# A change to a kernel

A Trainium2 kernel in raw Bass. Each change is traced through the code before it is run; then its result is given, and at the end why.

## The inputs

From the reference program:

~~~python
D_MODEL = 1024
BATCH = 1
SEQ = 512
DEPTH = 2
GRID_W = 64
CTX_LEN = 256
N_MIXERS = 3
RMS_EPS = 1e-6
CONV_WIDTH = 3
HGRN_HEADS = 8
HGRN_HEAD_DIM = D_MODEL // HGRN_HEADS
HGRN_CHUNK = 32
S5_GROUP = 16
S5_GROUPS = D_MODEL // S5_GROUP
S5_STATE = 64
S5_MIN_STEP = 1e-3
S5_MAX_STEP = 1e-1
S5_CLIP = 1e-4
PEER_HEADS = 8
PEER_NKEYS = 128
PEER_EXPERTS = PEER_NKEYS * PEER_NKEYS
PEER_QDIM = 256
PEER_HALF = PEER_QDIM // 2
PEER_TOPK = 16
PEER_BLOCK = 128
PEER_V_SCALE = 0.5
kernel_name = 'hybrid_conv_hgrn2_s5_peer_dit'
_drawn_inputs = setup_inputs
def setup_inputs(seed: int = 0) -> dict:
    key = jax.random.key(seed)
    ks = iter(jax.random.split(key, 40))
    nrm = lambda shape, scale: scale * jax.random.normal(next(ks), shape, jnp.float32)
    n_a, n_b, n_c = (_n_layers_of(kk) for kk in range(N_MIXERS))
    D = D_MODEL
    inv = D ** -0.5
    G, P, GC = S5_GROUPS, S5_STATE, S5_GROUP
    lam_im0 = math.pi * jnp.arange(P, dtype=jnp.float32)
    return {
        'x': nrm((BATCH, SEQ, D), 1.0),
        'c': nrm((BATCH, D), 1.0),
        'ctx': nrm((BATCH, CTX_LEN, D), 1.0),
        'c_ctx': nrm((D,), 1.0),
        'ada_w': nrm((DEPTH, D, 6 * D), 0.5 * inv),
        'ada_b': nrm((DEPTH, 6 * D), 0.02),
        'norm1_g': 1.0 + nrm((DEPTH, D), 0.02),
        'norm2_g': 1.0 + nrm((DEPTH, D), 0.02),
        'conv_w_in': nrm((n_a, D, 3 * D), inv),
        'conv_k': nrm((n_a, CONV_WIDTH, D), CONV_WIDTH ** -0.5),
        'conv_w_out': nrm((n_a, D, D), inv),
        'hgrn_w_in': nrm((n_b, D, 5 * D), inv),
        'hgrn_lb': nrm((DEPTH, 2, D), 0.1),
        'hgrn_norm_g': 1.0 + nrm((n_b, D), 0.02),
        'hgrn_w_out': nrm((n_b, D, D), inv),
        's5_lambda_re': -0.5 + nrm((n_c, 2, G, P), 0.01),
        's5_lambda_im': lam_im0 + nrm((n_c, 2, G, P), 0.01),
        's5_log_step': jax.random.uniform(next(ks), (n_c, 2, G), jnp.float32, math.log(S5_MIN_STEP), math.log(S5_MAX_STEP)),
        's5_b_re': nrm((n_c, G, P, GC), (2 * GC) ** -0.5),
        's5_b_im': nrm((n_c, G, P, GC), (2 * GC) ** -0.5),
        's5_c_re': nrm((n_c, 2, G, GC, P), (2 * P) ** -0.5),
        's5_c_im': nrm((n_c, 2, G, GC, P), (2 * P) ** -0.5),
        's5_d': nrm((n_c, D), 1.0),
        's5_w_glu': nrm((n_c, D, 2 * D), inv),
        'peer_w_q': nrm((DEPTH, D, PEER_HEADS * PEER_QDIM), inv),
        'peer_keys': nrm((DEPTH, PEER_HEADS, 2, PEER_NKEYS, PEER_HALF), PEER_HALF ** -0.5),
        'peer_u': nrm((DEPTH, PEER_EXPERTS, D), inv),
        'peer_v': nrm((DEPTH, PEER_EXPERTS, D), PEER_V_SCALE),
        'final_g': 1.0 + nrm((D,), 0.02),
    }
def setup_inputs(seed=0):
    import zlib
    import numpy as np
    out = dict(_drawn_inputs(seed))
    spreads = {}
    factors = {'ctx': 8.0,
     'c_ctx': 8.0,
     'norm1_g': 2.881,
     'norm2_g': 26.456,
     'hgrn_lb': 8.0,
     'hgrn_norm_g': 42.514,
     'final_g': 2.717}
    for name, (base, spread) in spreads.items():
        noise = np.random.default_rng([zlib.crc32(name.encode()), seed]).standard_normal(out[name].shape)
        drawn = base * np.exp(spread * noise) if base else spread * noise
        out[name] = __import__('jax').numpy.asarray(drawn.astype(out[name].dtype))
    for name, factor in factors.items():
        out[name] = (out[name] * factor).astype(out[name].dtype)
    return out
~~~

## The kernel

This version passes the check below. Parts that the changes do not touch are left out, as marked.

~~~python
from contextlib import ExitStack
import concourse.bass as bass
from concourse import mybir
from concourse.alu_op_type import AluOpType as ALU
ACT = mybir.ActivationFunctionType
AX = mybir.AxisListType
F32 = mybir.dt.float32
F32R = mybir.dt.float32r
BF16 = mybir.dt.bfloat16
U32 = mybir.dt.uint32
P = 128
D = 1024
KC = D // P
SEQ, CTX = 512, 256
TOK = SEQ + CTX
GRID_W = 64
HEADS = 8
TOPK = 16
NKEYS = 128
LISTS = 2 * HEADS
CHUNK = 32
XCH = SEQ // CHUNK
CCH = CTX // CHUNK
NCH = XCH + CCH
EPS = 1e-6
LOWEST = -3.0e38
RAW = 4
SPLIT = 2
STAGE_T = 32
QUAD = 4
# ... lines 31 to 37 stand in the diff
class Trunk:
    def __init__(self, nc, ctx, a):
        self.nc, self.a = nc, a
        def sb(name, shape, dt=F32):
            return ctx.enter_context(nc.sbuf_tensor(name, shape, dt))
        def sem(name):
            return ctx.enter_context(nc.semaphore(name))
        self.own = []
        self.own_ctx = ExitStack()
        self.xT = sb("xT", [P, KC, TOK])
        self.h_hi = sb("h_hi", [P, KC, SEQ], F32R)
        self.h_lo = sb("h_lo", [P, KC, SEQ], F32R)
        self.hc_hi = self.hc_lo = None
        self.raw = sb("w_raw", [P, RAW, D])
        self.w_hi = sb("w_hi", [P, SPLIT, D], F32R)
        self.w_lo = sb("w_lo", [P, SPLIT, D], F32R)
        self.ident = sb("ident", [P, P])
        self.ones = sb("ones", [P, P])
        self.iota = sb("iota", [P, P])
        self.eps = sb("eps", [P, 1])
        self.mod = sb("mod", [P, 2, 2, 48])
        self.gs = sb("gs", [P, 2, 2, 2, KC])
        self.gains = sb("gains", [P, 6, KC])
        self.lb = sb("lb", [P, 2, 2, KC])
        self.psum = ctx.enter_context(nc.psum_tensor("psum", [P, 8, 512], F32))
        self.raw_in = [sem(f"raw_in{i}") for i in range(RAW)]
        self.raw_at = [0] * RAW
        self.rows_in = [sem(f"rows_in{i}") for i in range(max(UBUF, *VBUF))]
        self.rows_at = [0] * len(self.rows_in)
        self.hi_done = sem("w_hi_done")
        self.lo_done = sem("w_lo_done")
        self.tile_done = sem("tile_product_done")
        self.acc_free = [sem(f"acc_free{x}") for x in range(2)]
# ... lines 71 to 76 stand in the diff
    def retire(self):
        with self.nc.Block() as block:
            @block.gpsimd
            def _(pool):
                for s in self.own:
                    pool.sem_clear(s)
        self.own = []
# ... lines 84 to 113 stand in the diff
                pe.matmul(out, wh, lo[:, k], start=False, stop=False)
                last = pe.matmul(out, wl, hi[:, k], start=False, stop=(k == KC - 1))
        if ks[-1] == KC - 1:
            last.then_inc(self.tile_done, 1)
    def wait_product(self, eng, i):
        eng.wait_ge(self.tile_done, i + (self.tiles + SPLIT + 1))
    def acc(self, s, tokens):
        return self.psum[:, self.wide * s:self.wide * s + self.wide, :].rearrange("p b n -> p (b n)")[:, 0:tokens]
    def count_rows(self, n, slots):
        for x in range(slots):
            self.rows_at[x] += 16 * len(range(x, n, slots))
    def end_stage(self, n, n_raw):
        self.tiles += n
        for s in range(n_raw):
            self.raw_at[s] += 16 * n // n_raw
def norm_scales(t, dve, layer, done):
# ... lines 130 to 134 left out
def stage_setup(t):
    nc, a = t.nc, t.a
    with ExitStack() as ctx:
        sb = lambda n, s, d=F32: ctx.enter_context(nc.sbuf_tensor(n, s, d))
# ... lines 139 to 145 left out
        row = sb("mod_row", [2, 6 * D])
# ... lines 147 to 152 left out
        N = 6 * D // 512
        with nc.Block() as block:
# ... lines 155 to 180 left out
            def _(act):
# ... lines 182 to 185 left out
                with act.Fori(0, N // 2) as q:
                    for s in range(2):
                        act.wait_ge(row_mm, q * 2 + (3 + s + 1))
                        act.activation(row[:, bass.ds(q * 1024 + s * 512, 512)], t.psum[0:2, s, :],
                                       ACT.Copy).then_inc(row_out, 1)
            @block.tensor
            def _(pe):
                pe.sem_inc(row_mm, 3)
                pe.sem_inc(row_out, 2)
                pe.sem_inc(t.lo_done, RAW)
                pe.sem_inc(t.tile_done, SPLIT)
# ... lines 197 to 213 left out
            def _(dve):
# ... lines 215 to 217 left out
                dve.tensor_tensor(lbr[:], lbr[:], lbm[:].unsqueeze(1).to_broadcast([P, 2, 2, KC]),
                                  ALU.subtract).then_inc(lb_step, 1)
# ... lines 220 to 229 left out
                dve.tensor_tensor(t.lb[:, 0], lbs[:], lbr[:, 0], ALU.subtract).then_inc(lb_step, 1)
# ... lines 231 to 239 left out
def stage_norm(t, layer, n, tokens):
# ... lines 241 to 245 left out
    with ExitStack() as ctx:
        sb = lambda nm, s, d=F32: ctx.enter_context(nc.sbuf_tensor(nm + tag, s, d))
# ... lines 248 to 254 left out
        xn_done, hi_done, lo_done = (t.sem(s + tag) for s in ("xn_", "hi_", "lo_"))
# ... lines 256 to 258 left out
        with nc.Block() as block:
            @block.scalar
            def _(act):
# ... lines 262 to 266 left out
                act.activation(rs[:], t.acc(0, tokens), ACT.Sqrt, bias=t.eps[:],
                               scale=1.0 / D).then_inc(root, 1)
                if final:
                    return
                for k in range(KC):
                    act.wait_ge(xn_done, len(segs) * (k + 1))
                    for t0, w, c in segs:
                        act.activation(h_hi[c][:, k], xn[:, k % 3, t0:t0 + w], ACT.Identity,
                                       bias=shift(k, c)).then_inc(hi_done, 1)
# ... lines 276 to 284 left out
            def _(dve):
# ... lines 286 to 299 left out
                def scaled(k):
                    if k >= 3:
                        dve.wait_ge(lo_done, len(segs) * (k - 2))
# ... lines 303 to 308 left out
                for k in range(KC):
                    if k + 2 < KC:
                        scaled(k + 2)
                    dve.wait_ge(hi_done, len(segs) * (k + 1))
                    for t0, w, c in segs:
                        dve.scalar_tensor_tensor(out=h_lo[c][:, k], in0=xn[:, k % 3, t0:t0 + w],
                                                 scalar=shift(k, c), in1=h_hi[c][:, k].bitcast(F32),
                                                 op0=ALU.add, op1=ALU.subtract).then_inc(lo_done, 1)
                dve.wait_ge(lo_done, len(segs) * KC)
# ... lines 318 to 326 left out
def stage_conv(t, y_hi, y_lo):
# ... lines 328 to 332 left out
    ADA = 48 * BODY // n
    with ExitStack() as ctx:
        sb = lambda nm, s, d=F32: ctx.enter_context(nc.sbuf_tensor(nm, s, d))
# ... lines 336 to 340 left out
        cond = sb("cond_rows", [P, 2, D])
        aw = sb("ada_rows", [P, ADA_SLOTS, D])
        product = sb("ada_product", [P, D])
        dots = sb("ada_dots", [P, 2, ADA])
        bias = sb("ada_bias1", [P, 2, 48])
        cond_in, cond_done, ada_done, mod_done = (t.sem("ada1_" + x) for x in ("cond_in", "cond", "dots", "mod"))
# ... lines 347 to 351 left out
        with nc.Block() as block:
            @block.sync
            def _(sp):
# ... lines 355 to 357 left out
                with sp.Fori(0, n // BODY) as q:
                    for i in range(BODY):
                        t.load(sp, t.a["conv_w_in"][bass.ds(q * BODY + i, 1)].rearrange("a p n -> p (a n)"),
                               q * BODY + i, i % RAW, RAW, None)
# ... lines 362 to 366 left out
            def _(pool):
                with pool.Fori(0, n // BODY) as q:
                    for i in range(BODY):
                        t.lo(pool, q * BODY + i, i % RAW, i % SPLIT)
            @block.tensor
            def _(pe):
                with pe.Fori(0, n // BODY) as q:
                    for i in range(BODY):
                        t.product(pe, q * BODY + i, i % SPLIT, t.moving(T))
            @block.scalar
            def _(act):
                def evac(q, i):
                    m = i // 3
                    c = q * (BODY // 3) + m
                    if i % 3 == 0:
                        t.wait_product(act, q * BODY + i)
                        act.wait_ge(z_done, c + 1)
                        act.activation(gc[:], t.acc(i % SPLIT, T), ACT.Copy).then_inc(gc_done, 1)
                        act.wait_ge(gc_done, c + 1)
                        act.sem_inc(t.acc_free[i % SPLIT], 1)
                    if i % 3 == 2:
                        act.wait_ge(y_done, c + 1)
                        act.activation(y_hi[:, bass.ds(c, 1), :].rearrange("p a n -> p (a n)"), y[:],
                                       ACT.Copy).then_inc(yhi_done, 1)
                act.wait_ge(cond_in, 16)
                act.activation(cond[:], cond[:], ACT.Silu).then_inc(cond_done, 1)
                with act.Fori(0, n // BODY) as q:
                    for i in range(BODY):
                        t.hi(act, q * BODY + i, i % RAW, i % SPLIT, q * (BODY // RAW) + i // RAW)
# ... lines 396 to 399 left out
            def _(dve):
# ... lines 401 to 405 left out
                def ada(q, j):
# ... lines 407 to 410 left out
                    for c in range(2):
                        dve.tensor_tensor_reduce(row if c else product[:], row, cond[:, c], 1.0, 0.0, ALU.mult,
                                                 ALU.add, dots[:, c, j:j + 1]).then_inc(ada_done, 1)
                with dve.Fori(0, n // BODY) as q:
                    for m in range(BODY // 3):
# ... lines 416 to 446 left out
                        dve.tensor_tensor(y_lo[:, bass.ds(c, 1), :].rearrange("p a n -> p (a n)"), y[:],
                                          y_hi[:, bass.ds(c, 1), :].rearrange("p a n -> p (a n)").bitcast(F32),
                                          ALU.subtract).then_inc(ylo_done, 1)
# ... lines 450 to 452 left out
                    dve.tensor_tensor(t.mod[:, 1, :, bass.ds(q * ADA, ADA)], dots[:],
# ... lines 454 to 459 left out
        t.end_stage(n, RAW)
def stage_mix_out(t, layer, w_name, tokens, moving):
    nc = t.nc
    segs = [(0, SEQ, 0)] + ([(SEQ, CTX, 1)] if tokens == TOK else [])
    with ExitStack() as ctx:
        tmp = ctx.enter_context(nc.sbuf_tensor(f"mix{layer}", [P, 2, tokens], F32))
        copied, added = t.sem(f"mix_copied{layer}"), t.sem(f"mix_added{layer}")
        with nc.Block() as block:
            @block.sync
            def _(sp):
                for i in range(KC):
                    t.load(sp, t.a[w_name][i], i, i % RAW, RAW, None)
            @block.gpsimd
            def _(pool):
                for i in range(KC):
                    t.lo(pool, i, i % RAW, i % SPLIT)
            @block.tensor
            def _(pe):
                for i in range(KC):
                    t.product(pe, i, i % SPLIT, moving)
            @block.scalar
            def _(act):
                def evac(i):
# ... lines 483 to 485 left out
                    act.activation(tmp[:, i % 2], t.acc(i % SPLIT, tokens),
                                   ACT.Copy).then_inc(copied, 1)
                    act.wait_ge(copied, i + 1)
                    act.sem_inc(t.acc_free[i % SPLIT], 1)
                for i in range(KC):
                    t.hi(act, i, i % RAW, i % SPLIT, i // RAW)
# ... lines 492 to 504 left out
        t.end_stage(KC, RAW)
def stage_rank(t, layer, tokens, top, top_i, h_tok):
# ... lines 507 to 510 left out
    with ExitStack() as ctx:
        sb = lambda nm, s, d=F32: ctx.enter_context(nc.sbuf_tensor(nm + tag, s, d))
        keys = sb("keys", [P, LISTS, NKEYS])
        qT = sb("qT", [P, 2, tokens])
        sc = sb("sc", [P, 2, blocks, NKEYS])
# ... lines 516 to 524 left out
        with nc.Block() as block:
            @block.sync
            def _(sp):
                sp.dma_start(keys[:], t.a["peer_keys"][layer]).then_inc(k_in, 16)
                with sp.Fori(0, n // BODY) as q:
                    for i in range(BODY):
                        t.load(sp, t.a[f"peer_w_q{layer}"][bass.ds(q * BODY + i, 1)].rearrange(
                            "a p n -> p (a n)"), q * BODY + i, i % RAW, RAW, None)
            @block.gpsimd
            def _(pool):
                with pool.Fori(0, n // BODY) as q:
                    for i in range(BODY):
                        t.lo(pool, q * BODY + i, i % RAW, i % SPLIT)
            @block.tensor
            def _(pe):
# ... lines 540 to 557 left out
                t.product(pe, 0, 0, t.moving(tokens))
                turn_h(pe)
                with pe.Fori(0, n // BODY - 1) as q:
                    for i in range(BODY):
                        t.product(pe, q * BODY + (i + 1), (i + 1) % SPLIT, t.moving(tokens))
                        scores(q * BODY + i, i)
                for i in range(n - BODY, n):
                    if i + 1 < n:
                        t.product(pe, i + 1, (i + 1) % SPLIT, t.moving(tokens))
                    scores(i, i)
            @block.scalar
            def _(act):
                act.sem_inc(s_done, 1)
                act.sem_inc(taken, 2)
                def query(c, i):
                    t.wait_product(act, c)
                    act.wait_ge(s_mm, c + 1)
                    act.activation(qT[:, i % 2], t.acc(i % SPLIT, tokens),
                                   ACT.Copy).then_inc(q_done, 1)
                    act.wait_ge(q_done, c + 1)
                    act.sem_inc(t.acc_free[i % SPLIT], 1)
                def score(c, i):
                    act.wait_ge(s_mm, c + 3)
                    act.wait_ge(taken, c + 1)
                    for h in range(0, blocks, 4):
                        m = min(4, blocks - h)
                        last = act.activation(sc[:, i % 2, h:h + m], t.psum[:, 4 + h // 4, 0:m * P].rearrange(
                            "p (b k) -> p b k", k=P), ACT.Copy)
# ... lines 586 to 589 left out
                for i in range(SPLIT):
                    t.hi(act, i, i % RAW, i % SPLIT, 0)
                for s in range(S):
                    act.wait_ge(h_turned, s + 1)
                    act.activation(h_tok[:, s], t.psum[:, 6:8, :].rearrange("p b n -> p (b n)"),
                                   ACT.Copy).then_inc(h_tok_done, 1)
                with act.Fori(0, n // BODY - 1) as q:
                    for i in range(BODY):
                        c = q * BODY + i
                        query(c, i)
                        t.hi(act, c + SPLIT, (i + SPLIT) % RAW, i % SPLIT, q + (i + SPLIT) // RAW)
                        score(c, i)
                for i in range(n - BODY, n):
                    query(i, i)
                    if i + SPLIT < n:
                        t.hi(act, i + SPLIT, (i + SPLIT) % RAW, i % SPLIT, (i + SPLIT) // RAW)
                    score(i, i)
            @block.vector
            def _(dve):
                for s in range(S):
                    t0 = tokens - (S - s) * P
                    hi, lo = (t.hc_hi, t.hc_lo) if t0 >= SEQ else (t.h_hi, t.h_lo)
                    at = slice(t0 % SEQ, t0 % SEQ + P)
                    dve.tensor_tensor(h_sum[:, s], hi[:, :, at].bitcast(F32), lo[:, :, at].bitcast(F32),
# ... lines 614 to 641 left out
                        dve.tensor_copy(dst(top_i), i8[:, s].rearrange("p b a k -> p b (a k)")).then_inc(taken_v, 1)
                        dve.wait_ge(taken_v, c * 2 + 2)
                        dve.sem_inc(taken, 1)
        t.end_stage(n, RAW)
def stage_gates(t, layer, tokens, top, top_i, h_tok, idx, weight, g_dram, act_dram):
    nc = t.nc
    S = SPARSE[layer]
    blocks = tokens // P
    dense = blocks - S
    Td = dense * P
    lead = LEAD[layer]
    per = (NKEYS - lead) // dense
    GB = P // 4
    gap = per * KC // GB
    assert lead + dense * per == NKEYS and per * KC == gap * GB
# ... lines 657 to 663 stand in the diff
    with ExitStack() as ctx:
        sb = lambda nm, s, d=F32: ctx.enter_context(nc.sbuf_tensor(nm + tag, s, d))
        cand = sb("cand", [P, HEADS, K, K])
        pick = cand
        best = sb("best", [P, HEADS, K])
        pos = sb("pos", [P, HEADS, K], U32)
        half_u = sb("half_u", [P, 2, HEADS * K], U32)
        half = sb("half", [P, 2, HEADS * K])
        topf = sb("topf", [P, LISTS, K])
        sel = sb("sel", [P, 4, HEADS * K])
        ex = sb("ex", [P, HEADS, K])
        den = sb("den", [P, HEADS])
        gate_T = sb("gate_T", [P, 2, 2, P])
        eq_i = sb("eq_i", [P, EQ, 4, P], F32R)
        eq_j = sb("eq_j", [P, EQ, 4, P], BF16)
        oj = sb("oj", [P, OJ, 2, 4, P], F32R)
        stage = sb("stage", [P, 2, NKEYS, STAGE_T])
# ... lines 681 to 686 stand in the diff
        dv, ex_in, ex_done, h_ready = (t.sem(x + tag) for x in ("dv", "ex_in", "ex_done", "h_ready"))
        sel_ready, sel_T, oh_ready, oj_ready = (t.sem(x + tag) for x in ("sel_ready", "sel_T", "oh_ready", "oj_ready"))
        g_mm, g_cp = (t.sem(x + tag) for x in ("g_mm", "g_cp"))
        stored = [t.sem(f"stored{x}{tag}") for x in range(2)]
        idx_done, u_used, pre_gelu = (t.sem(x + tag) for x in ("idx_done", "u_used", "pre_gelu"))
        u_in, u_at = t.rows_in, list(t.rows_at)
        END = NKEYS * KC
        def start(b):
            return (lead + b * per) * KC
        def at(g):
            return start(g // GB) + g % GB * gap + gap // 2
        group_at = {at(g): g for g in range(dense * GB)}
        turn_at = {start(b) - 12: b for b in range(dense)}
        order = [(lead * KC // 2, True, 0), (lead * KC - 14, False, 0)]
        for b in range(1, max(dense, S)):
            order += [(start(b - 1) + per * KC // 3 * 2 // (2 if b < dense else 1), True, b)] if b < S else []
            order += [(start(b) - 16, False, b)] if b < dense else []
        def dots_by(p):
            p0 = lead * KC // 2 + 16
            return max(0, min(dots, dots * (p - p0) // (END - 16 - p0)))
        turn_h = [next(p for p in range(END) if dots_by(p) >= P * s) for s in range(1, S)]
        def on_pool(c):
            return c < lead or c % 2
        with nc.Block() as block:
            @block.vector
            def _(dve):
                bc = lambda ap, shape: ap.to_broadcast(shape)
                steps, here, dotted, turned = [0], [0], [0], [0]
                def step(ins):
                    steps[0] += 1
                    ins.then_inc(dv, 1)
                    dve.wait_ge(dv, steps[0])
# ... lines 719 to 725 stand in the diff
                        s, r = d // P, d % P
                        if r == 0:
                            dve.wait_ge(h_ready, s + 1)
                        dve.wait_ge(u_in[d % UBUF], u_at[d % UBUF] + 16 * (d // UBUF + 1))
                        row = ubuf[:, d % UBUF].rearrange("p (b n) -> p b n", b=2)
                        dve.scalar_tensor_tensor(out=row, in0=row, scalar=1.0, in1=h_row, op0=ALU.mult,
                                                 op1=ALU.mult,
                                                 accum_out=pre_act[:, s, r:r + 1]).then_inc(u_used, 1)
                        dotted[0] += 1
                def sel_in(b):
                    dve.wait_ge(sel_T, b + 1)
                    if b >= 2:
                        dve.wait_ge(oj_ready, (b - 1) * GB)
                    step(dve.tensor_copy(gate_T[:, b % 2].rearrange("p c x -> p (c x)"),
                                         t.psum[:, 6 + b % 2, 2 * P:4 * P]))
                def one_hots(g):
                    b, r = g // GB, g % GB * 4
                    if g % GB == 0:
                        sel_in(b)
                    if g >= EQ:
                        dve.wait_ge(g_mm, g - EQ + 1)
                        dve.wait_ge(oj_ready, g - EQ + 1)
                    for c, eq in ((0, eq_i), (1, eq_j)):
                        x = t.psum[:, 6 + b % 2, c * P + r:c * P + r + 4]
                        last = dve.tensor_tensor(eq[:, g % EQ], bc(t.iota[:].unsqueeze(1), [P, 4, P]),
                                                 bc(x.unsqueeze(2), [P, 4, P]), ALU.is_equal)
                    last.then_inc(oh_ready, 1)
                def advance(upto):
# ... lines 754 to 760 stand in the diff
                            dots_to(dots_by(p))
                        here[0] += 1
                def select(b, sparse, between):
                    tb = top[:, b].rearrange("p (h c) k -> p h c k", c=2)
                    step(dve.tensor_tensor(cand[:], bc(tb[:, :, 0, :].unsqueeze(3), [P, HEADS, K, K]),
                                           bc(tb[:, :, 1, :].unsqueeze(2), [P, HEADS, K, K]), ALU.add))
                    between()
                    flat = lambda h: cand[:, h].rearrange("p a b -> p (a b)")
                    for part in range(2):
                        o = 8 * part
                        t.settle(dve)
                        for h in range(HEADS):
                            last = dve.max(best[:, h, o:o + 8], flat(h))
                        step(last)
                        between()
# ... lines 776 to 788 left out
                    step(dve.tensor_single_scalar(half_u[:, 1], pf, 15, ALU.bitwise_and))
                    dve.tensor_copy(topf[:], top_i[:, b])
                    step(dve.tensor_copy(half[:], half_u[:]))
                    step(dve.tensor_tensor(ex[:], best[:], bc(best[:, :, 0:1], [P, HEADS, K]), ALU.subtract))
                    dve.sem_inc(ex_in, 1)
                    tf = topf[:].rearrange("p (h c) k -> p h c k", c=2)
                    if turned[0]:
                        dve.wait_ge(sel_T, turned[0])
                    for c in range(2):
                        step(dve.tensor_tensor(
                            pick[:], bc(half[:, c].rearrange("p (h k) -> p h k", k=K).unsqueeze(3), [P, HEADS, K, K]),
                            bc(t.iota[:, 0:K].unsqueeze(1).unsqueeze(1), [P, HEADS, K, K]), ALU.is_equal))
                        between()
                        step(dve.tensor_tensor(pick[:], pick[:], bc(tf[:, :, c, :].unsqueeze(2), [P, HEADS, K, K]),
                                               ALU.mult))
                        between()
# ... lines 805 to 810 stand in the diff
                        calls[0] += 1
                        advance(begin + (end - begin) * calls[0] // 13)
                    select(dense + b if sparse else b, sparse, between)
                    dve.wait_ge(ex_done, n + 1)
                    step(dve.tensor_reduce(den[:], ex[:], AX.X, ALU.add))
                    step(dve.reciprocal(den[:], den[:]))
                    gate = weight[:, b] if sparse else ex[:].rearrange("p h k -> p (h k)")
                    step(dve.tensor_tensor(gate.rearrange("p (h k) -> p h k", k=K), ex[:],
                                           bc(den[:].unsqueeze(2), [P, HEADS, K]), ALU.mult))
                    if sparse:
                        step(dve.scalar_tensor_tensor(out=idx[:, b], in0=sel[:, 1], scalar=float(NKEYS),
                                                      in1=sel[:, 0], op0=ALU.mult, op1=ALU.add))
                        dve.sem_inc(idx_done, 1)
                    else:
                        step(dve.tensor_copy(sel[:, 2].bitcast(F32R), gate))
                        step(dve.tensor_tensor(sel[:, 3].bitcast(F32R), gate, sel[:, 2], ALU.subtract))
# ... lines 827 to 830 left out
                dots_to(dots)
# ... lines 832 to 835 left out
            def _(pe):
# ... lines 837 to 841 left out
                        last = pe.transpose(t.psum[:, 6 + b % 2, c * P:(c + 1) * P], sel[:, c], t.ident[:])
                    last.then_inc(sel_T, 1)
                def group(g):
                    pe.wait_ge(oj_ready, g + 1)
                    if g >= 2:
                        pe.wait_ge(g_cp, g - 1)
                    for j in range(4):
                        for x in range(2):
                            last = pe.matmul(t.psum[:, 4 + g % 2, j * P:(j + 1) * P], eq_i[:, g % EQ, j],
                                             oj[:, g % OJ, x, j], start=(x == 0), stop=(x == 1))
                    last.then_inc(g_mm, 1)
                for c in range(NKEYS):
                    for k in range(KC):
                        p = c * KC + k
                        if p in turn_at:
# ... lines 857 to 863 stand in the diff
                    act.sem_inc(stored[x], 16)
# ... lines 865 to 872 stand in the diff
                    act.sem_inc(t.acc_free[c % SPLIT], 1)
                def scale_group(g):
                    act.wait_ge(oh_ready, g + 1)
                    if g >= OJ:
                        act.wait_ge(g_mm, g - OJ + 1)
                    b, r = g // GB, g % GB * 4
                    for j in range(4):
                        for x in range(2):
                            last = act.activation(oj[:, g % OJ, x, j], eq_j[:, g % EQ, j], ACT.Copy,
                                                  scale=gate_T[:, b % 2, x, r + j:r + j + 1])
                    last.then_inc(oj_ready, 1)
                def store_group(g):
                    s, x = g // STAGE_G, g % STAGE_G
                    if x == 0:
                        act.wait_ge(stored[s % 2], 16 * (s // 2 + 1))
                    act.wait_ge(g_mm, g + 1)
                    act.activation(stage[:, s % 2, :, 4 * x:4 * x + 4],
                                   t.psum[:, 4 + g % 2, :].rearrange("p (t j) -> p j t", j=NKEYS),
                                   ACT.Copy).then_inc(g_cp, 1)
                def exps(n):
                    act.wait_ge(ex_in, n + 1)
                    act.activation(ex[:], ex[:], ACT.Exp).then_inc(ex_done, 1)
                def h_copy(s):
                    if s:
# ... lines 897 to 903 stand in the diff
                exp_at = {ends[n] + (ends[n + 1] - ends[n]) * 8 // 13: n for n in range(blocks)}
                for p in range(END):
                    if p in exp_at:
                        exps(exp_at[p])
                    if p in turn_h:
                        h_copy(turn_h.index(p) + 1)
                    if p + 8 in group_at:
                        scale_group(group_at[p + 8])
                    if p - 2 in group_at:
                        store_group(group_at[p - 2])
                    if p % KC == KC - 1:
                        ahead(p // KC)
                for g in range(dense * GB):
                    if at(g) + 2 >= END:
                        store_group(g)
                for s in range(S):
                    act.wait_ge(u_used, (s + 1) * P)
                    act.activation(pre_act[:, s], pre_act[:, s], ACT.Gelu).then_inc(pre_gelu, 1)
            @block.gpsimd
            def _(pool):
                rows = t.a[f"peer_u_rows{layer}"].rearrange("j i d -> (j i) d")
                asked = 0
# ... lines 926 to 933 stand in the diff
                        d = asked
                        if d % P == 0:
                            pool.wait_ge(idx_done, d // P + 1)
                        if d >= UBUF:
                            pool.wait_ge(u_used, d - UBUF + 1)
                        pool.indirect_dma_start(
                            out=ubuf[:, d % UBUF], out_offset=None, in_=rows,
                            in_offset=bass.IndirectOffsetOnAxis(ap=idx[:, d // P, d % P:d % P + 1],
                                                                axis=0)).then_inc(u_in[d % UBUF], 16)
                        asked += 1
            @block.sync
            def _(sp):
                def load(c):
                    name, x = ("peer_u", c) if c < NKEYS else ("peer_v", c - NKEYS)
                    t.load(sp, t.a[f"{name}{layer}"][x], c, c % RAW, RAW, None)
# ... lines 949 to 952 left out
                                 stage[:, s % 2].rearrange("p (g j) t -> p g (j t)", j=QUAD)).then_inc(stored[s % 2], 16)
                for i in range(RAW):
                    load(i)
                for p in range(END):
                    g = group_at.get(p - 4, 0)
                    if g % STAGE_G == STAGE_G - 1:
                        store(g)
                    if p % KC == KC - 1:
                        c = p // KC
                        sp.wait_ge(gelu_done, c + 1)
                        sp.dma_start(act_dram[c], act_f[:, c % 2]).then_inc(spilled[c % 2], 16)
                        load(c + RAW)
                if at(dense * GB - 1) + 4 >= END:
                    store(dense * GB - 1)
                n = dense * STAGES
# ... lines 968 to 974 stand in the diff
    nc = t.nc
    S = SPARSE[layer]
    Td = tokens - S * P
    NB = VBUF[layer]
    tag = f"e{layer}"
    n = NKEYS
    last_q = n // QUAD - 1
    A = 4
    with ExitStack() as ctx:
        sb = lambda nm, s, d=F32: ctx.enter_context(nc.sbuf_tensor(nm + tag, s, d))
        gt = sb("gt", [P, 2, QUAD * Td])
        act_f = sb("act_f", [P, A, Td])
        a_hi = sb("a_hi", [P, 2, Td], F32R)
        a_lo = sb("a_lo", [P, 2, Td], F32R)
        vbuf = sb("v_rows", [P, NB, D])
        acc = sb("row_sum", [P, S, D])
# ... lines 991 to 995 left out
        with nc.Block() as block:
            @block.sync
            def _(sp):
# ... lines 999 to 1006 left out
                def quad(q, more):
                    for i in range(QUAD):
                        c = q * QUAD + i
                        if more or i < 2:
                            act_load(c + 2, (i + 2) % A)
                        if i == 0 and more:
                            sp.wait_ge(g_in, q * 16 + 16)
                            quad_load(q + 1)
                        if more:
                            t.load(sp, t.a[f"peer_v{layer}"][bass.ds(c + RAW, 1)].rearrange("a p n -> p (a n)"),
                                   c + RAW, i, RAW, None)
# ... lines 1018 to 1037 left out
            def _(pe):
                def quad(q, begin, end):
                    for i in range(QUAD):
                        c, s = q * QUAD + i, i % 2
                        pe.wait_ge(alo_done, c + (A + 1))
                        pe.wait_ge(t.lo_done, c + (t.tiles + RAW + 1))
                        for d in range(KC):
                            vh, vl = (v[:, s, d * P:(d + 1) * P] for v in (t.w_hi, t.w_lo))
# ... lines 1046 to 1049 left out
                        last.then_inc(t.tile_done, 1)
# ... lines 1051 to 1062 left out
            def _(act):
                def high(c, i):
                    act.wait_ge(gated, c + (QUAD + 2))
                    act.wait_ge(t.tile_done, c + (t.tiles + 1))
                    act.activation(a_hi[:, i % 2], act_f[:, i % A], ACT.Copy).then_inc(ahi_done, 1)
                def quad(q, more):
                    for i in range(QUAD):
                        c = q * QUAD + i
                        if more or i < QUAD - 1:
                            high(c + 1, i + 1)
                        if more or i < QUAD - 2:
                            t.hi(act, c + 2, (i + 2) % RAW, i % SPLIT, q + (i + 2) // RAW)
                for i in range(SPLIT):
                    t.hi(act, i, i, i, 0)
# ... lines 1077 to 1082 left out
            def _(dve):
# ... lines 1084 to 1090 left out
                def low(c, x):
                    dve.wait_ge(ahi_done, c + 1)
                    dve.tensor_tensor(a_lo[:, x % 2], act_f[:, x], a_hi[:, x % 2].bitcast(F32),
                                      ALU.subtract).then_inc(alo_done, 1)
                def add_row(q, c, i, s):
                    slot = (i * S + s) % NB
                    turn = 16 * (QUAD * S // NB)
                    dve.wait_ge(v_in[slot], q * turn + (v_at[slot] + 16 * ((i * S + s) // NB + 1)))
                    dve.wait_ge(v_used, c * S + (s + 1))
                    dve.scalar_tensor_tensor(out=acc[:, s], in0=vbuf[:, slot],
                                             scalar=weight[:, s, bass.ds(c, 1)], in1=acc[:, s], op0=ALU.mult,
                                             op1=ALU.add).then_inc(v_used, 1)
                def quad(q, more):
                    for i in range(QUAD):
                        c = q * QUAD + i
                        nxt = more or i < QUAD - 1
                        if nxt:
                            gate(q + (i + 1) // QUAD, c + 1, (i + 1) % QUAD, (i + 1) % A)
                            t.lo(dve, c + 1, (i + 1) % RAW, (i + 1) % SPLIT)
                        add_row(q, c, i, 0)
                        if nxt:
                            low(c + 1, (i + 1) % A)
# ... lines 1113 to 1115 left out
                t.lo(dve, 0, 0, 0)
                low(0, 0)
# ... lines 1118 to 1137 left out
        t.end_stage(n, RAW)
def stage_hgrn(t, y):
# ... lines 1140 to 1151 left out
    with ExitStack() as ctx:
        sb = lambda nm, s, d=F32: ctx.enter_context(nc.sbuf_tensor(nm, s, d))
# ... lines 1154 to 1168 left out
        state = [t.raw[:, N_RAW:RAW].rearrange("p a (c x) -> p (a c) x", x=P), sb("state1", [P, XCH, P])]
# ... lines 1170 to 1185 left out
        with nc.Block() as block:
# ... lines 1187 to 1193 left out
            def _(pool):
# ... lines 1195 to 1216 left out
                def lo(q, j):
                    t.lo(pool, q * BODY + j, j % N_RAW, j % SPLIT)
                def turn(q, u, more):
                    if more:
                        for i in range(PER if more == 1 else PER - SPLIT):
                            lo(q, PER * (u + 1) + SPLIT + i)
                for j in range(PER + SPLIT):
                    lo(0, j)
                turns(pool, turn)
            @block.tensor
            def _(pe):
                def bank(x):
                    return t.psum[:, 4 + x]
                def tile(q, u, i, ks=range(KC)):
                    j = PER * u + i
                    t.product(pe, q * BODY + j, j % SPLIT, t.moving(TOK if i < 3 else SEQ), ks)
# ... lines 1233 to 1250 left out
                def key_values(h, between):
# ... lines 1252 to 1255 left out
                    for x in range(len(KVG)):
                        if between and x:
                            for i, ks in between[x - 1]:
                                tile(*i, ks)
# ... lines 1260 to 1280 left out
                def turn(q, u, more):
                    h = q * 2 + u
                    nxt = lambda i: tile(q, u + 1, i) if more else None
# ... lines 1284 to 1289 left out
                    if more:
# ... lines 1291 to 1298 left out
                    if more:
# ... lines 1300 to 1309 left out
            def _(act):
                def hi(q, j):
                    t.hi(act, q * BODY + j, j % N_RAW, j % SPLIT, q * (BODY // N_RAW) + j // N_RAW)
                def evac(q, u, i, more=1):
# ... lines 1314 to 1318 left out
                    func = (ACT.Sigmoid, ACT.Sigmoid, ACT.Copy, ACT.Silu, ACT.Silu)[i]
# ... lines 1320 to 1323 left out
                    if more == 1 or i < PER - SPLIT:
                        hi(q, j + SPLIT)
                def copy_tokens(h, x):
                    dst = (v_tok, kd_tok[0], kd_tok[1])[x]
                    act.wait_ge(S["tok_mm"], h * 3 + (x + 1))
                    for g0, g1 in ((0, 4), (4, BLK)):
                        last = act.activation(dst[:, g0:g1], t.psum[:, 4 + g0 // 4, 0:(g1 - g0) * P].rearrange(
                            "p (g x) -> p g x", x=P), ACT.Copy)
# ... lines 1332 to 1336 left out
                def turn(q, u, more):
                    h = q * 2 + u
                    nxt = lambda i: evac(q, u + 1, i, more) if more else None
# ... lines 1340 to 1356 left out
                    if more:
# ... lines 1358 to 1362 left out
                    act.activation(o, t.psum[:, 7], ACT.Copy).then_inc(S["o_cp"], 1)
# ... lines 1364 to 1368 left out
                for j in range(SPLIT):
                    hi(0, j)
# ... lines 1371 to 1376 left out
            def _(dve):
# ... lines 1378 to 1391 left out
                def turn(q, u, more):
                    h = q * 2 + u
                    dve.wait_ge(S["q_in"], h + 1)
                    for d in range(2):
                        dve.wait_ge(S["b_done"], h * 2 + (d + 1))
                        dve.tensor_tensor(av(e[d]), bcl(av(b[d])[:, :, LAST[d]:LAST[d] + 1], NCH), av(b[d]),
                                          ALU.subtract).then_inc(S["d2"], 1)
                        dve.tensor_tensor(xv(qm[d]), xv(b[d]), bcl(xv(b[d])[:, :, MID[d]:MID[d] + 1], XCH),
                                          ALU.subtract).then_inc(S["d1"], 1)
# ... lines 1401 to 1423 left out
                    if more:
# ... lines 1425 to 1460 left out
def stage_split(t, y):
    nc = t.nc
    hi_done, lo_done = t.sem("y_hi_done"), t.sem("y_lo_done")
    with nc.Block() as block:
        @block.scalar
        def _(act):
            for k in range(KC):
                act.activation(t.h_hi[:, k, 0:SEQ], y[:, k], ACT.Copy).then_inc(hi_done, 1)
        @block.vector
        def _(dve):
            for k in range(KC):
                dve.wait_ge(hi_done, k + 1)
                dve.tensor_tensor(t.h_lo[:, k, 0:SEQ], y[:, k], t.h_hi[:, k, 0:SEQ].bitcast(F32),
                                  ALU.subtract).then_inc(lo_done, 1)
            dve.wait_ge(lo_done, KC)
def hybrid_trunk(nc, a):
    with ExitStack() as ctx:
# ... lines 1478 to 1481 left out
        act_dram = [nc.dram_tensor(f"acts{i}", [NKEYS, P, T], F32, kind="Internal").ap() for i, T in enumerate(dense)]
        stage_setup(t)
        for layer, tokens in enumerate((TOK, SEQ)):
            with ExitStack() as mix:
# ... lines 1486 to 1493 left out
                else:
# ... lines 1495 to 1497 left out
                    stage_mix_out(t, layer, "hgrn_w_out", tokens, t.moving(SEQ))
            with ExitStack() as pick:
# ... lines 1500 to 1502 left out
                with ExitStack() as lists:
                    sb = lambda n, s, d=F32: lists.enter_context(nc.sbuf_tensor(f"{n}{layer}", s, d))
                    h_tok = sb("h_tok", [P, S, D])
# ... lines 1506 to 1516 left out
def kernel(**inputs):
# ... lines 1518 to 1524 left out
    def tiles(w):
        k, m = w.shape
        return w.reshape(k // P, P, m // P, P).transpose(2, 1, 0, 3).reshape(m // P, P, k)
    def grouped(w, order):
        tl = tiles(w).reshape(-1, KC, P, D)
        return tl[order].transpose(1, 0, 2, 3).reshape(-1, P, D)
    send = {
# ... lines 1532 to 1535 left out
        "ada_w1": i["ada_w"][1].T.reshape(48, P, D),
        "cond_rows": np.broadcast_to(np.stack([i["c"][0].reshape(D), i["c_ctx"].reshape(D)]), (P, 2, D)),
# ... lines 1538 to 1543 left out
        "conv_w_out": tiles(i["conv_w_out"][0]),
        "hgrn_w_in": grouped(i["hgrn_w_in"][0], [2, 3, 1, 0, 4]),
        "hgrn_w_out": tiles(i["hgrn_w_out"][0]),
        "peer_keys": i["peer_keys"].reshape(2, LISTS, NKEYS, P).transpose(0, 3, 1, 2),
    }
    for n in range(2):
        send[f"peer_w_q{n}"] = tiles(i["peer_w_q"][n])
        u = i["peer_u"][n].reshape(NKEYS, NKEYS, KC, P)
        send[f"peer_u{n}"] = u.transpose(1, 3, 2, 0).reshape(NKEYS, P, D)
        send[f"peer_u_rows{n}"] = i["peer_u"][n].reshape(NKEYS, NKEYS, D).transpose(1, 0, 2)
        send[f"peer_v{n}"] = i["peer_v"][n].reshape(NKEYS, NKEYS, D).transpose(1, 0, 2)
# ... lines 1555 to 1562 left out
    return np.ascontiguousarray(out.transpose(2, 1, 0)).reshape(1, SEQ, D)
~~~

## The check

Each version is built for the chip and then run in the instruction-level simulator with its race detector on. The run must end, and the outputs must be finite and agree with the reference within bounds. A version can fail by a data race, a semaphore race, a deadlock, NaN or inf, wrong values, a read of memory that it has not written, or a refusal by the build. The simulator fills memory that was never written with NaN and refuses most reads of bytes that still belong to an earlier tile. The race detector takes semaphore waits and drains, with what follows from them, as order. Queue order serves between TensorE's matmuls and transposes, except in the row-tile case below; on another engine it does not order a compute instruction's write after an earlier compute instruction's read, whatever the distance. It also counts as data races, when nothing orders them, two engines on one PSUM bank and 32-partition quadrant, reads included; two matmuls from different row tiles of one tiling mode into one bank and quadrant; and two Pool instructions in which different Q7 cores both read or both write the same 16 partitions, the cores being counted from each operand's start partition. A wait on an engine's compute instruction covers its earlier compute instructions. Most reads of SBUF or PSUM bytes last written under another tensor's name are refused, padding included.

## Change 1, to the kernel above

~~~diff
--- before.py
+++ after.py
@@ -31,7 +31,7 @@
 GROUPS = NKEYS // QUAD
 SPARSE = (2, 1)
 LEAD = (16, 20)
-UBUF = 5
+UBUF = 4
 VBUF = (8, 4)
 def banks(tokens):
     return [(t0, min(512, tokens - t0)) for t0 in range(0, tokens, 512)]
@@ -71,6 +71,7 @@
         self.settled = sem("settled")
         self.tiles = 0
         self.wide = 2
+        self.more = []
     def sem(self, name):
         self.own.append(self.own_ctx.enter_context(self.nc.semaphore(name)))
         return self.own[-1]
@@ -84,30 +85,33 @@
         self.own_ctx.close()
     def settle(self, eng):
         eng.sem_inc(self.settled, 1)
+    def weights(self, x):
+        if x < SPLIT:
+            return self.w_hi[:, x, :], self.w_lo[:, x, :]
+        return self.more[x - SPLIT]
     def load(self, sp, src, i, slot, n_raw, turn):
         sp.wait_ge(self.lo_done, i + (self.tiles + RAW - n_raw + 1))
         sp.dma_start(self.raw[:, slot, :], src).then_inc(self.raw_in[slot], 16)
     def hi(self, act, i, slot, s, turn):
         act.wait_ge(self.raw_in[slot], turn * 16 + (self.raw_at[slot] + 16))
-        act.wait_ge(self.tile_done, i + (self.tiles + 1))
-        act.activation(self.w_hi[:, s, :], self.raw[:, slot, :], ACT.Copy).then_inc(self.hi_done, 1)
+        act.wait_ge(self.tile_done, i + (self.tiles + 1 - len(self.more)))
+        act.activation(self.weights(s)[0], self.raw[:, slot, :], ACT.Copy).then_inc(self.hi_done, 1)
     def lo(self, pool, i, slot, s):
         pool.wait_ge(self.hi_done, i + (self.tiles + 1))
-        pool.tensor_tensor(self.w_lo[:, s, :], self.raw[:, slot, :], self.w_hi[:, s, :].bitcast(F32),
-                           ALU.subtract).then_inc(self.lo_done, 1)
+        hi, lo = self.weights(s)
+        pool.tensor_tensor(lo, self.raw[:, slot, :], hi.bitcast(F32), ALU.subtract).then_inc(self.lo_done, 1)
     def context_h(self, scope, tag):
         self.hc_hi = scope.enter_context(self.nc.sbuf_tensor("hc_hi" + tag, [P, KC, CTX], F32R))
         self.hc_lo = scope.enter_context(self.nc.sbuf_tensor("hc_lo" + tag, [P, KC, CTX], F32R))
     def moving(self, tokens):
         x = [(self.h_hi[:, :, 0:min(tokens, SEQ)], self.h_lo[:, :, 0:min(tokens, SEQ)])]
         return x + ([(self.hc_hi[:], self.hc_lo[:])] if tokens == TOK else [])
-    def product(self, pe, i, s, moving, ks=range(KC)):
+    def product(self, pe, i, s, moving, ks=range(KC), w=None):
         if ks[0] == 0:
             pe.wait_ge(self.lo_done, i + (self.tiles + RAW + 1))
             pe.wait_ge(self.acc_free[s], i // 2 + (self.tiles // 2 + 1))
         for k in ks:
-            wh = self.w_hi[:, s, k * P:(k + 1) * P]
-            wl = self.w_lo[:, s, k * P:(k + 1) * P]
+            wh, wl = (x[:, k * P:(k + 1) * P] for x in self.weights(s if w is None else w))
             for n, (hi, lo) in enumerate(moving):
                 out = self.psum[:, self.wide * s + n, 0:hi.shape[2]]
                 pe.matmul(out, wh, hi[:, k], start=(k == 0), stop=False)
@@ -657,7 +661,7 @@
     tag = f"g{layer}"
     K = TOPK
     STAGES, STAGE_G = P // STAGE_T, STAGE_T // 4
-    EQ, OJ = 3, 2
+    EQ, OJ, W = 2, 2, SPLIT + 1
     dots = S * P
     moving = t.moving(Td)
     t.wide = 1
@@ -681,6 +685,7 @@
         act_f = sb("act_g", [P, 2, Td])
         ubuf = sb("u_rows", [P, UBUF, D])
         pre_act = sb("pre_act", [P, S, P])
+        t.more = [(sb("w_hi", [P, D], F32R)[:], sb("w_lo", [P, D], F32R)[:])]
         h_row = t.psum[:, 2:4, :]
         gelu_done = t.sem("gelu_done" + tag)
         spilled = [t.sem(f"spilled{x}{tag}") for x in range(2)]
@@ -719,7 +724,7 @@
                 def low(c):
                     if c < NKEYS and not on_pool(c):
                         dve.wait_ge(t.lo_done, c + (t.tiles + RAW))
-                        t.lo(dve, c, c % RAW, c % SPLIT)
+                        t.lo(dve, c, c % RAW, c % W)
                 def dots_to(upto):
                     while dotted[0] < upto:
                         d = dotted[0]
@@ -754,7 +759,7 @@
                     while here[0] < min(upto, END):
                         p = here[0]
                         if p % KC == 0:
-                            low(p // KC + 1)
+                            low(p // KC + 2)
                         if p + 14 in group_at:
                             one_hots(group_at[p + 14])
                         if p % 2:
@@ -805,6 +810,7 @@
                         step(dve.tensor_reduce(sel[:, c].rearrange("p (h k) -> p h k", k=K), pick[:], AX.X, ALU.add))
                         between()
                     return sparse
+                low(1)
                 for n, (end, sparse, b) in enumerate(order):
                     begin, calls = here[0], [0]
                     def between():
@@ -857,7 +863,7 @@
                             turn(turn_at[p])
                         if p in group_at:
                             group(group_at[p])
-                        t.product(pe, c, c % SPLIT, moving, [k])
+                        t.product(pe, c, c % SPLIT, moving, [k], c % W)
             @block.scalar
             def _(act):
                 for x in range(2):
@@ -865,8 +871,8 @@
                     act.sem_inc(spilled[x], 16)
                 def ahead(c):
                     t.wait_product(act, c)
-                    if c + SPLIT < NKEYS:
-                        t.hi(act, c + SPLIT, (c + SPLIT) % RAW, c % SPLIT, (c + SPLIT) // RAW)
+                    if c + W < NKEYS:
+                        t.hi(act, c + W, (c + W) % RAW, c % W, (c + W) // RAW)
                     act.wait_ge(spilled[c % 2], 16 * (c // 2 + 1))
                     act.activation(act_f[:, c % 2], t.acc(c % SPLIT, Td), ACT.Gelu).then_inc(gelu_done, 1)
                     act.wait_ge(gelu_done, c + 1)
@@ -897,7 +903,7 @@
                         act.wait_ge(u_used, s * P)
                     act.activation(h_row, h_tok[:, s].rearrange("p (b n) -> p b n", b=2),
                                    ACT.Copy).then_inc(h_ready, 1)
-                for i in range(SPLIT):
+                for i in range(W):
                     t.hi(act, i, i, i, 0)
                 h_copy(0)
                 ends = [0] + [end for end, _, _ in order]
@@ -926,8 +932,8 @@
                 for c in range(NKEYS):
                     if on_pool(c):
                         pool.wait_ge(t.lo_done, c + (t.tiles + RAW))
-                        t.lo(pool, c, c % RAW, c % SPLIT)
-                    upto = dots if c == NKEYS - 1 else dots_by(c * KC) + UBUF
+                        t.lo(pool, c, c % RAW, c % W)
+                    upto = dots if c == NKEYS - 1 else dots_by((c - 3) * KC) + UBUF
                     if c * KC < lead * KC // 2 + 8:
                         upto = 0
                     while asked < min(dots, upto):
@@ -968,7 +974,7 @@
                 for x in range(2):
                     sp.wait_ge(spilled[x], 16 * (NKEYS // 2 + 1))
                     sp.wait_ge(stored[x], 16 * (n // 2 + 1))
-        t.wide = 2
+        t.wide, t.more = 2, []
         t.count_rows(dots, UBUF)
         t.end_stage(NKEYS, RAW)
 def stage_experts(t, layer, tokens, idx, weight, g_dram, act_dram):
~~~

### Trace

1. Hunks in order:
- `UBUF` goes 5→4: `u_rows`, `rows_in`, `count_rows`.
- `self.more = []` is new in `Trunk`.
- `weights(x)` is new. `hi`, `lo` and `product` address through it, `hi` waits `len(self.more)` less, and `product` takes `w`.
- `EQ` goes 3→2, `OJ` stays 2, `W = 3`.
- New SBUF tensors `w_hi`+tag and `w_lo`+tag, `[P, D]` F32R, are held in `t.more`.
- DVE `low` uses slot `c % W`.
- `low(p // KC + 2)` replaces `+ 1`, and `low(1)` comes before the order loop.
- PE passes `c % W`.
- ACT `ahead` prepares `c + W`, and the prologue runs three `hi`.
- Pool uses `c % W` and asks for rows to `dots_by((c - 3) * KC) + UBUF`.
- `t.more` is reset at the end.

2. Names and operands. `sb` appends the tag, giving `w_hig0` and `w_log0`, which differ from `w_hi`. Slot 2 is first written by `hi(2)`, all 1024 columns, then read by `lo(2)`, which waits `hi_done`. `w_log0` is written whole by `lo(2)` before product 2 reads it. ACT, Pool and DVE write SBUF here and PE only reads, all legal. `w if w is None` is written as `s if w is None else w`, so w=0 is kept. Other stages pass no `w`, and `more` is empty there.

3. Does `hi` overwrite weights still in use? `tile_done` holds 2 + tiles + products finished. `hi(3)` into slot 0 waits for tiles + 3, thus one product finished: product 0, the last reader of slot 0. `hi(50)` waits tiles + 50, so 48 products (0..47) are finished and slot 2's user 47 is among them. `hi(127)` waits for product 124. The first three waits are tiles+0, +1, +2, met by the preload of 2. The earlier `lo` read of the slot is ordered through `lo_done` → PE → `tile_done`. No overlap.

4. `lo` order. `low` and Pool both wait `lo_done >= c + tiles + 4`, which is `lo(c-1)` complete, so increments from two engines stay in a chain. Are all columns covered? DVE owns even c ≥ lead. In layer 0, `low(16)` runs at p=112 and `low(126)` at p=992; 128 and above are rejected by `c < NKEYS`. `low(1)` is a no-op since 1 < lead. `low(0)` belongs to Pool. Each column is done exactly once. `load(i)` waits for `lo(i-4)`, so raw slots are safe with a lead of three.

5. PSUM accumulators remain `c % SPLIT` with `acc_free[s]`; only the weight slot changed. Product c still waits for evacuation c-2.

6. One-hots with two slots. `one_hots(g)` waits `g_mm >= g-1` and `oj_ready >= g-1`, so group g-2 has read `eq_i` and scale g-2 has read `eq_j`. Can this cycle? Layer 0: dense 4, per 28, gap 7, and `at` is uniformly 7 apart. DVE at p = at(g)-14 waits for PE group g-2, located exactly at p. That group needs scale g-2 on ACT at p-8 and store g-4 at p-12; PE's product column there needs `acc_free` from ACT at or before p-1. ACT at position q needs one-hots issued at q-6 or earlier. All point backward. For a block's first group DVE is at start-11, where it also needs the turn at PE position start-12; `sel_ready` comes from the selection ending at start-16. Layer 1 has gap 9, so the waited group is at p-4. No cycle here.

7. Can `low(m+2)` at DVE p=8m hang? It needs `hi(m+2)`, issued in `ahead(m-1)` at ACT p=8m-1, the same distance as before. ACT there needs product m-1, for which DVE's part was done at 8(m-3). It also needs `lo(m+1)`: if Pool owns it, Pool must leave iteration m, whose last request waits `u_used` of `dots_by(8(m-3))`, reached by DVE near 8m-23. Backward.

8. Does Pool request rows late enough to starve DVE? Layer 0: 256 dots, `dots_by(p) = 256(p-80)//928`, so four rows are 14.5 positions. For DVE at p the first useful x=8(c-3) is at most about p-7. Pool at c may need `hi(c)` from ACT at x+7, at most p. ACT at p depends on one-hots at p-6 or earlier, which holds.
 The special point is `turn_h`: `dots_by(544)=128`, so ACT stops at 544 until 128 dots are done, at DVE p=545. Pool c=69 allows 123+4=127 rows, c=70 allows 125+4=129. `hi(69)` is issued at ACT 535, `low(70)` at DVE 544 needs ACT 543, and column 70 is not Pool's. Row 127 is therefore requested without ACT passing 544.
 At the end, DVE p=1009 wants 256 rows; Pool c=127 has `upto = dots`, and its `hi(127)` is at ACT 999. At the start, c=9 gives 0+4 rows after `idx_done` 1, signalled after DVE's segment to 64; no DVE `low` comes before 112. Layer 1 has 128 dots over 912, so four rows span 28 positions, looser.

9. Exps: ACT waits at 8/13 of each segment. With 12 `between` calls and six after `ex_in`, six come before, so DVE has reached only 6/13 when it signals. The ACT positions DVE then needs are at most its own. This closes, though some `between` lines are left out.

10. Row semaphores. The DVE wait is `u_at + 16 * (d // 4 + 1)` for slot d%4. The request for d waits `u_used >= d-3`, so d-4 is read. `count_rows(dots, 4)` adds 16·64 per slot in layer 0, matching the requests. `rows_in` still has eight entries.

11. Space, layer 0 gates, per partition. Trunk: xT 24576, h pair 32768, raw 16384, weights 16384, small 2884: 92996. Lists: top and top_i 12288 if of the shape used, h_tok 8192, idx and weight 2048. Gates: cand 8192, small selection data 6688, gate_T 2048, eq_i 4096, eq_j 2048, oj 8192, stage 32768, act_g 4096, u_rows 16384, pre_act 1024, new pair 8192: 93728. Sum 209252 with context h released, and the Trainium skill's usable figure is about 208 KiB = 212992. Growth is 8192-4096-3072 = 1024. The scope of `context_h` and some allocations are left out, so this is likely rather than closed.

12. The next stage: `t.more` is emptied after the Block, so experts' `hi(0)` waits tiles+1 again, with tiles advanced by 128. `peer_v` prefetches 128..131 wait for `lo` 124..127. Balanced.

13. Weighing: no broken count or unordered access appears. The riskiest new access is `hi(c+3)` writing slot c%3, closed by `self.tiles + 1 - len(self.more)`. Space and the tight Pool/DVE pacing leave some doubt; the forecast is a pass.

Verdict before the run: it passes the check (chance of passing: 85 in 100).

### Result

The version passed the check.

## Why change 1 passed

A near version deadlocked:

~~~text
DeadlockException: Deadlock detected!
simulate(): machine quiescent with 5 timeline(s) still parked — deadlock:
  Core 0: PL waits for DVE, DVE waits for PL.
  The program has branches, so an instruction said to be still to come may never run.
  Core 0: PL is stuck at I-13057 (RegisterMove, just before kernel.py:945): u_usedg0 (Sem194) is 12 and must be >= 13. DVE I-4224 (TensorScalarPtr, kernel.py:736) would add 1, but comes 2 instructions after I-4221, where DVE is stuck; 243 more instructions would add to it.
[cut]
~~~

From that version to this one:

~~~diff
--- before.py
+++ after.py
@@ -934,5 +934,5 @@
                         pool.wait_ge(t.lo_done, c + (t.tiles + RAW))
                         t.lo(pool, c, c % RAW, c % W)
-                    upto = dots if c == NKEYS - 1 else dots_by(c * KC) + UBUF
+                    upto = dots if c == NKEYS - 1 else dots_by((c - 3) * KC) + UBUF
                     if c * KC < lead * KC // 2 + 8:
                         upto = 0
~~~

The easiest place to break is the pair DVE and Pool. `low(p // KC + 2)` makes DVE at p = 8m wait for `lo(m+1)`. When m+1 is odd, Pool writes it, after leaving iteration m and its row requests. The last request there, with d = upto - 1, waits for `u_used` to reach `upto - UBUF`, whatever `UBUF` is.

In the near version that is `dots_by(8m)`. DVE makes these dots only at odd p, after the `low` at 8m. In layer 0, `dots_by(127)` is 12 and `dots_by(128)` is 256·48 // 928 = 13. Pool in c = 16 has `upto` = 17, and row 16 needs `u_used` 13. DVE at p = 128 enters `low(18)`, which needs Pool's `lo(17)`. The message shows exactly 12 against 13 on `u_usedg0`, with PL and DVE waiting on each other; the line of DVE's wait is likely `low`, since the text is cut.

`dots_by((c - 3) * KC) + UBUF` asks only for `dots_by(104)` + 4 = 10 rows there, needing `u_used` 6. In general it needs `dots_by(8(m-3))`, finished at or before p = 8m-23. The kernel before the change was protected by `low(p // KC + 1)`: Pool had to leave only iteration m-1, needing `dots_by(8(m-1))`, already done. The rule comes from the waits in the code.

On a chip. No chip run of this version is shown, and a pass in the simulator leaves that open.

The trace in hindsight. The forecast was right. Step 7 decided it: it named Pool's last request before `lo(m+1)` and found its dots finished near 8m-23. Step 8 covered the opposite danger, rows asked for too late. One detail of step 6 is false: for block 0 the selection ends at `lead * KC - 14`, which is start-14, and only the later blocks use start-16; the turn at start-12 still comes after it, so the conclusion stands. The recounted figures of step 8 hold: 127 and 129 rows at c = 69 and 70, the stop at 544, row 256 at 1009. Step 9 leaned partly on left-out `between` lines, and step 11 on left-out allocations and the release of context h. The result settles both, since the build found space and the run ended.

To carry over. When a change makes one engine wait for another's work one tile further ahead, recheck each throttle the other engine passes before that work: the count it waits for must be reached by the first engine before its own new wait.
